# A change to a kernel

A Trainium2 kernel in raw Bass. Each change is traced through the code before it is run; then its result is given, and at the end why.

## The inputs

From the reference program:

~~~python
D_MODEL = 1024
BATCH = 1
SEQ = 256
DEPTH = 2
HEAD_DIM = 64
A_HEADS = 8
A_KV = 2
B_HEADS = 8
B_KV = 2
C_HEADS = 16
D_FF = 2816
GRID_W = 64
Q_BLOCK = 128
WINDOW = 128
NA_KH = 8
NA_KW = 16
ROPE_THETA = 10000.0
EPS = 1e-6
EVEN_IN = (A_HEADS + 2 * A_KV + B_HEADS + 2 * B_KV) * HEAD_DIM
EVEN_OUT = (A_HEADS + B_HEADS) * HEAD_DIM
ODD_IN = 3 * C_HEADS * HEAD_DIM
ODD_OUT = C_HEADS * HEAD_DIM
NEG_INF = -1e30
DEPTH_2 = 1
N_META = 16
BLK = 128
META_BLK = BLK
MLA_HEADS = 6
MLA_Q_RANK = 256
MLA_KV_RANK = 128
MLA_NOPE = 64
MLA_ROPE = 32
MLA_V = 64
DIFF_HEADS = 4
DIFF_QK = 32
DIFF_V = 2 * DIFF_QK
SWA_HEADS = 6
SWA_KV_HEADS = 2
SWA_HD = 64
REL_BUCKETS = 32
REL_MAX_DIST = 128
N_BIAS_HEADS = DIFF_HEADS + SWA_HEADS
D_FF_2 = -(-(8 * D_MODEL) // (3 * 256)) * 256
NEG_INF_2 = -1e30
D_IN = sum(IN_WIDTHS)
IN_OFFSETS = tuple(sum(IN_WIDTHS[:i + 1]) for i in range(len(IN_WIDTHS) - 1))
D_MIX = MLA_HEADS * MLA_V + DIFF_HEADS * DIFF_V + SWA_HEADS * SWA_HD
def setup_inputs(seed=0):
    out = dict(first_inputs(seed))
    for name, value in second_inputs(seed + 1).items():
        if name != "x":
            out[name + "_2"] = value
    return out
def setup_inputs(seed=0):
    import zlib
    import numpy as np
    out = dict(_drawn_inputs(seed))
    spreads = {}
    factors = {'a_q_norm': 5.744,
     'a_k_norm': 6.304,
     'b_sink': 8.0,
     'c_rel_bias': 2.761,
     'attn_norm_2': 3.943,
     'mla_q_norm_2': 8.0,
     'mla_kv_norm_2': 8.0,
     'diff_lambda_2': 64.0,
     'diff_subln_2': 39.177,
     'swa_sinks_2': 43.236,
     'ffn_norm_2': 4.041,
     'final_norm_2': 8.119}
    for name, (base, spread) in spreads.items():
        noise = np.random.default_rng([zlib.crc32(name.encode()), seed]).standard_normal(out[name].shape)
        drawn = base * np.exp(spread * noise) if base else spread * noise
        out[name] = __import__('jax').numpy.asarray(drawn.astype(out[name].dtype))
    for name, factor in factors.items():
        out[name] = (out[name] * factor).astype(out[name].dtype)
    return out
~~~

## The kernel

This version passes the check below. Parts that the changes do not touch are left out, as marked.

~~~python
import math
from contextlib import ExitStack
import numpy as np
import concourse.bass as bass
from concourse import mybir
F32 = mybir.dt.float32
F32R = mybir.dt.float32r
ACT = mybir.ActivationFunctionType
ALU = mybir.AluOpType
AX = mybir.AxisListType
P = 128
D = 1024
SEQ = 256
TT = SEQ // P
KT = D // P
FF = 2816
FT = FF // P
RING = 6
# ... lines 19 to 24 stand in the diff
KH, KW = 8, 16
META = 16
KEYS2 = SEQ + META
KEY_AT = (0, P + META)
META_AT = P
SEEN = (P + META, KEYS2)
NEG = -1e30
THETA = 10000.0
# ... lines 33 to 41 left out
ODD_GROUPS = [(c, 512) for c in range(2 * D, ODD_IN, 512)]
PAIRS = 8
# ... lines 44 to 57 left out
MROWS = 64
# ... lines 59 to 108 left out
def constants():
    parts = constant_parts()
# ... lines 111 to 120 left out
STEPS = [("ffn", 3 * FT), ("even", 12), ("out", KT), ("ffn", 3 * FT), ("ffn", 3 * FT), ("odd", 24),
         ("out", KT), ("ffn", 3 * FT), ("second", IN2_BLOCKS), ("out", KT), ("ffn", 3 * FT)]
FIRST = [sum(n for _, n in STEPS[:i]) for i in range(len(STEPS))]
BLOCKS = sum(n for _, n in STEPS)
# ... lines 125 to 149 left out
        at = [h in z for z in SWA_PAIRS].index(True)
# ... lines 151 to 157 left out
EVEN_U, ODD_U, SECOND_U = make_units()
# ... lines 159 to 164 left out
PAIR_NO, BANK_NO = {}, {}
# ... lines 166 to 198 left out
def build(nc, a, out):
    ctx = ExitStack()
    with ctx:
        def sb(name, shape, dt=F32):
            return ctx.enter_context(nc.sbuf_tensor("sb_" + name, shape, dt))
        def sem(name):
            return ctx.enter_context(nc.semaphore(name))
        w_raw = sb("w_raw", [P, RING, BLK])
        w_hi = sb("w_hi", [P, RING, BLK], F32R)
        w_lo = sb("w_lo", [P, RING, BLK], F32R)
# ... lines 209 to 221 left out
        small = sb("small", [P, 640])
# ... lines 223 to 232 left out
        gain_last = qt[:, 0:4, :].rearrange("p a c -> p (a c)")
# ... lines 234 to 240 left out
        gu = ctx.enter_context(nc.psum_tensor("gu", [P, 2, 2, 512], F32))
# ... lines 242 to 254 left out
        xn = flat[:, 3584:3584 + TT * D].rearrange("p (t c) -> p t c", t=TT)
# ... lines 256 to 266 left out
        inner_sq = flat[:, 0:2048].rearrange("p (b c) -> p b c", b=4)
# ... lines 268 to 291 left out
            return x[:, 2 * b:2 * b + 2, :].rearrange("p k c -> p (k c)")
        meta_x, meta_xn = mwork[:, 0:D], mwork[:, D:2 * D]
        sq_sum, mean_sq, rstd = small[:, 0:24], small[:, 24:48], small[:, 48:72]
        hsum, hmean, hrstd = small[:, 72:104], small[:, 104:136], small[:, 136:168]
        neg_max, p_sum, e_sink, p_rcp = (
            small[:, c:c + TT * N_PB].rearrange("p (b t) -> p b t", b=N_PB) for c in range(460, 460 + 4 * TT * N_PB, TT * N_PB))
        sinks, neg_sinks = small[:, 184:198], small[:, 200:214]
# ... lines 299 to 305 stand in the diff
        q_gain_col, q_gain_swap = small[:, 448:449], small[:, 449:450]
        cq_gain_col, ckv_gain_col = small[:, 456:458], small[:, 458:459]
        r_square, r_scale = small[:, 452:454], small[:, 454:456]
        k_gain, sub_gain = head_gain[:, 0:HD], head_gain[:, HD:2 * HD]
        loaded = [sem(f"loaded{i}") for i in range(RING)]
        gain_rows_loaded, gain_turned, gain_ready = sem("gain_rows_loaded"), sem("gain_turned"), sem("gain_ready")
        gains_loaded, ones_set = sem("gains_loaded"), sem("ones_set")
        bias_loaded = [sem(f"bias_loaded{i}") for i in range(N_BT)]
        x_loaded, consts_loaded, stored, dist_stored = sem("x_loaded"), sem("consts_loaded"), sem("stored"), sem("dist_stored")
        hi_done, lo_done, block_used = sem("hi_done"), sem("lo_done"), sem("block_used")
        squares, pool_step, rstd_ready, xn_ready = sem("squares"), sem("pool_step"), sem("rstd_ready"), sem("xn_ready")
        x_turned, h_hi, h_split, x_updated = sem("x_turned"), sem("h_hi"), sem("h_split"), sem("x_updated")
# ... lines 318 to 323 stand in the diff
        k_turned, k_copied, chunk_ready = sem("k_turned"), sem("k_copied"), sem("chunk_ready")
        latent_scaled, rot_copied, diff_scaled, diff_turned = sem("latent_scaled"), sem("rot_copied"), sem("diff_scaled"), sem("diff_turned")
        rot_half, w_qb_loaded = sem("rot_half"), sem("w_qb_loaded")
        meta_squares, meta_rstd, meta_xn_ready, meta_turned = sem("meta_squares"), sem("meta_rstd"), sem("meta_xn_ready"), sem("meta_turned")
        meta_hi, meta_split, out_squares, out_rstd = sem("meta_hi"), sem("meta_split"), sem("out_squares"), sem("out_rstd")
        half_copied, gu_summed, tanh_done, gated_ready = sem("half_copied"), sem("gu_summed"), sem("tanh_done"), sem("gated_ready")
        hidden_ready, hidden_hi, hidden_split = sem("hidden_ready"), sem("hidden_hi"), sem("hidden_split")
        y_first, dve_step, y_bank = sem("y_first"), sem("dve_step"), sem("y_bank")
        proj_ready, head_sums, head_rstd, prep_done = sem("proj_ready"), sem("head_sums"), sem("head_rstd"), sem("prep_done")
        meta_ready, job_done, job_copied = sem("meta_ready"), sem("job_done"), sem("job_copied")
        meta_exchanged, tile_out = sem("meta_exchanged"), sem("tile_out")
        scores_ready, max_ready, exp_ready = sem("scores_ready"), sem("max_ready"), sem("exp_ready")
        probs_ready, probs_turned, probs_t_ready = sem("probs_ready"), sem("probs_turned"), sem("probs_t_ready")
        pv_done, out_hi, out_split = sem("pv_done"), sem("out_hi"), sem("out_split")
        last_gain_loaded = sem("last_gain_loaded")
        q_table_loaded, even_row_made, even_row_copied = sem("q_table_loaded"), sem("even_row_made"), sem("even_row_copied")
        raw_copied, swapped, q_half, q_ready = sem("raw_copied"), sem("swapped"), sem("q_half"), sem("q_ready")
        keys_squared = sem("keys_squared")
        qk_ready, odd_row_made, odd_row_copied = sem("qk_ready"), sem("odd_row_made"), sem("odd_row_copied")
        near_gathered, near_loaded, near_masked, near_stored = sem("near_gathered"), sem("near_loaded"), sem("near_masked"), sem("near_stored")
        lam_sums, lam_exp, dist_done, dist_ready = sem("lam_sums"), sem("lam_exp"), sem("dist_done"), sem("dist_ready")
        tables_ready, diff_hi, diff_split = sem("tables_ready"), sem("diff_hi"), sem("diff_split")
        row_made, row_copied, scaled = sem("row_made"), sem("row_copied"), sem("scaled")
        expanded, ident_loaded = sem("expanded"), sem("ident_loaded")
        diff_copied, latent_made = sem("diff_copied"), sem("latent_made")
        latent_copied, latent_loaded = sem("latent_copied"), sem("latent_loaded")
# ... lines 350 to 388 left out
        def _(sp):
            def load(n, slot, src, width):
                if not isinstance(n, int) or n >= RING:
                    sp.wait_ge(lo_done, n - RING + 1)
                dst = w_raw[:, slot, 0:width[0] * width[1]].rearrange("p (k c) -> p k c", k=width[0])
                sp.dma_start(dst, src).then_inc(loaded[slot], 16)
# ... lines 395 to 422 left out
            for t in range(TT):
                sp.dma_start(x_rows[:, t, :], a["x"][0, t * P:(t + 1) * P, :]).then_inc(x_loaded, 16)
            for step in PLAN:
                if step[0] == "ffn":
                    ffn_loads(FIRST[step[1]], *FFN_W[step[2]])
                if step[0] == "mix":
# ... lines 429 to 439 left out
                    if step[2] == "second":
# ... lines 441 to 452 left out
                        for h0, h1 in SWA_PAIRS:
                            if h1 - h0 == 1:
                                load(n, n % RING, w_in_v[:, :, IN2_SQ + HD * h0:IN2_SQ + HD * h0 + P], (KT, P))
                            else:
                                sp.wait_ge(lo_done, n - RING + 1)
                                dst = w_raw[:, n % RING, :].rearrange("p (k c) -> p k c", k=KT)
                                for i, h in enumerate((h0, h1)):
                                    c0 = IN2_SQ + HD * h
                                    sp.dma_start(dst[:, :, HD * i:HD * i + HD], w_in_v[:, :, c0:c0 + HD]).then_inc(loaded[n % RING], 16)
# ... lines 462 to 466 left out
                    if step[2] == "odd":
                        for pair in range(PAIRS):
                            for c0 in (pair * P, D + pair * P):
                                load(n, n % RING, w_in_v[:, :, c0:c0 + P], (KT, P))
                                n += 1
                    for k in OUT_ORDER[step[2]]:
                        load(n, n % RING, w_out[k * P:(k + 1) * P, :].rearrange("p (k c) -> p k c", k=1), (1, D))
                        n += 1
# ... lines 475 to 481 stand in the diff
        def _(pool):
            steps = [0]
            def chain(ins):
                steps[0] += 1
                ins.then_inc(pool_step, 1)
                pool.wait_ge(pool_step, steps[0])
            def sum_inner_squares():
                acc = sq_acc[:, 1, :]
                pool.wait_ge(inner_squares, 2)
                chain(nc.gpsimd.tensor_tensor(acc, inner_sq[:, 0, :], inner_sq[:, 1, :], ALU.add))
                pool.wait_ge(inner_squares, 3)
                chain(nc.gpsimd.tensor_tensor(acc, acc, inner_sq[:, 2, :], ALU.add))
                pool.wait_ge(inner_squares, 4)
                chain(nc.gpsimd.tensor_tensor(acc, acc, inner_sq[:, 3, :], ALU.add))
                nc.gpsimd.tensor_tensor(acc[:, 0:SEQ], acc[:, 0:SEQ], acc[:, SEQ:2 * SEQ], ALU.add).then_inc(inner_added, 1)
            def power(dst, src, rows=P):
                return nc.gpsimd.tensor_tensor(dst, src, minus_half[0:rows, :].broadcast_to([rows, src.shape[1]]), ALU.pow)
            def norm_rstd(j):
                i, c = INDEX[j], RSTD_COL[j]
                if j == 0:
                    pool.wait_ge(row_squares, TT)
                    chain(nc.gpsimd.tensor_scalar(mean_sq[:, c:c + TT], sq_sum[:, c:c + TT], 1.0 / D, EPS, ALU.mult, ALU.add))
                    power(rstd[:, c:c + TT], mean_sq[:, c:c + TT]).then_inc(rstd_ready, 1)
# ... lines 505 to 518 left out
                power(rstd[:, c:c + TT], mean_sq[:, c:c + TT]).then_inc(rstd_ready, 1)
            def rows_rstd(done, count, rows, c, sem_out):
                pool.wait_ge(done, count)
                chain(nc.gpsimd.tensor_scalar(mean_sq[0:rows, c:c + 1], sq_sum[0:rows, c:c + 1], 1.0 / D, EPS, ALU.mult, ALU.add))
                power(rstd[0:rows, c:c + 1], mean_sq[0:rows, c:c + 1], rows).then_inc(sem_out, 1)
            def head_norm(count, c0, c1, width, rows=P):
                pool.wait_ge(head_sums, count)
# ... lines 526 to 566 left out
            def axial_keys():
# ... lines 568 to 571 left out
                parts = lambda z: z.rearrange("p (h a c) -> p h a c", h=2, a=2)
# ... lines 573 to 607 left out
            def near_table():
# ... lines 609 to 615 left out
                for g in range(2):
# ... lines 617 to 624 left out
                    for r in range(0, 4 * n_rows, 2):
                        nc.gpsimd.tensor_tensor(rows[:, r:r + 2], rows[:, r:r + 2], mask, ALU.add).then_inc(near_masked, 1)
# ... lines 627 to 633 left out
            def load_constants():
# ... lines 635 to 652 left out
                pool.dma_start(gain_meta, a["attn_norm_2"][0][None, :].broadcast_to([META, D])).then_inc(consts_loaded, 16)
# ... lines 654 to 714 left out
                    head_norm(6, 0, 2, 256)
                    head_norm(7, 2, 4, 128)
                    head_norm(8, 4, 5, 128, MROWS)
                    scale_latents()
                    turn_key_rows()
                    load_biases(BIASES["second"][0] + N_BT + 3, N_BIAS - N_BT - 3)
                    head_norm(9, 8, 16, HD)
# ... lines 722 to 729 stand in the diff
            def split_hi(n, slot, loads, w=BLK, first=False):
                act.wait_ge(loaded[slot], 16 * loads)
                if not first:
                    act.wait_ge(block_used, n - RING + 1)
                nc.scalar.activation(w_hi[:, slot, 0:w], w_raw[:, slot, 0:w], ACT.Copy).then_inc(hi_done, 1)
            def split_any(n):
                if n < BLOCKS:
                    split_hi(n, n % RING, loads_of(n), WIDTH_OF[n], n < RING)
            def norm(j):
                i, g = INDEX[j], GAIN_COL[j]
                if j == 0:
                    c = RSTD_COL[0]
                    def squares_of(t):
                        nc.scalar.activation(xn[:, t, :], x_rows[:, t, :], ACT.Square, accum_out=sq_sum[:, c + t:c + t + 1]).then_inc(row_squares, 1)
                    def gained(b):
                        act.wait_ge(x_turned, b + 1)
                        for e in range(2):
                            k = 2 * b + e
                            nc.scalar.activation(act_t[:, k, 0:SEQ], y[:, b, e * SEQ:(e + 1) * SEQ], ACT.Copy, scale=gain_t[:, g + k:g + k + 1]).then_inc(h_hi, 1)
# ... lines 749 to 764 left out
                for b in range(4):
                    act.wait_ge(x_updated, 4 * i + b + 1)
                    for k in (2 * b, 2 * b + 1):
                        nc.scalar.activation(act_t[:, k, 0:SEQ], x[:, k, :], ACT.Copy, scale=gain_t[:, g + k:g + k + 1]).then_inc(h_hi, 1)
                    nc.scalar.activation(x_sq[:, b, :], x_bank(b), ACT.Square).then_inc(squares, 1)
                if j == 7:
                    g6 = GAIN_COL[INNER]
                    for b in range(4):
                        for c, k in enumerate((2 * b, 2 * b + 1)):
                            ins = nc.scalar.activation(inner_sq[:, b, c * SEQ:(c + 1) * SEQ], x[:, k, :], ACT.Square, scale=gain_t[:, g6 + k:g6 + k + 1])
                        ins.then_inc(inner_squares, 1)
            def meta_square():
                act.wait_ge(consts_loaded, 16 * N_CONSTS)
                c = RSTD_COL[META_NORM]
                nc.scalar.activation(meta_xn[0:META, :], meta_x[0:META, :], ACT.Square, accum_out=sq_sum[0:META, c:c + 1]).then_inc(meta_squares, 1)
            def meta_to_hi():
                act.wait_ge(meta_turned, 1)
                src = y[:, 2, 0:KT * META].rearrange("p (k c) -> p k c", k=KT)
                for d in range(2):
                    ins = nc.scalar.activation(meta_v[:, :, d, d, :], src, ACT.Copy)
                ins.then_inc(meta_hi, 1)
            def final_norm():
                c = RSTD_COL[FINAL]
                act.wait_ge(y_first, 1)
                nc.scalar.activation(xn[:, 0, :], y[:, 0:2, :].rearrange("p h c -> p (h c)"), ACT.Square,
                                     accum_out=sq_sum[:, c:c + 1]).then_inc(out_squares, 1)
                act.wait_ge(y_first, 2)
                nc.scalar.activation(inner_sq[:, 0, :], y[:, 2, :], ACT.Square, scale=D ** -0.5, accum_out=last_means[:, 0:1]).then_inc(last_squares, 1)
                act.wait_ge(block_used, BLOCKS)
# ... lines 794 to 802 stand in the diff
            def tanh(tile, b):
                act.wait_ge(scaled, tile * 2 + 1)
                nc.scalar.activation(tanhs[:, b, :], sums[:, b, 0, :], ACT.Tanh, scale=0.5).then_inc(tanh_done, 1)
            def hidden_to_hi(tile, n_free, b, h=None):
                act.wait_ge(hidden_ready, tile + 1)
                if n_free is not None:
                    act.wait_ge(block_used, n_free + 1)
                nc.scalar.activation(hid_t[:, b if h is None else h, 0, :], hidden[:, b, :], ACT.Copy).then_inc(hidden_hi, 1)
            def ffn(n0, tile0):
# ... lines 812 to 815 left out
                nc.scalar.activation(rstd_row, y[:, 0, 0:SEQ], ACT.Copy).then_inc(row_copied, 1)
# ... lines 817 to 855 left out
            def exp(un):
# ... lines 857 to 859 left out
                if plain:
                    act.wait_ge(head_rstd, 2 + un.out[0])
                    scales = query_scale(un)
                    for t in range(TT):
                        ins = nc.scalar.activation(prob[:, b, t, 0:SEQ], gu[:, un.u % 2, 0, t * SEQ:(t + 1) * SEQ], ACT.Exp,
                                                   scale=scales[:, t:t + 1], bias=neg_max[:, b, t:t + 1], accum_out=p_sum[:, b, t:t + 1])
                    ins.then_inc(exp_ready, 1)
                    return
                for t in range(TT):
                    w = width_of(un, t)
                    ins = nc.scalar.activation(prob[:, b, t, 0:w], prob[:, b, t, 0:w], ACT.Exp,
                                               bias=neg_max[:, b, t:t + 1], accum_out=p_sum[:, b, t:t + 1])
# ... lines 872 to 874 left out
            def copy_probs(un):
# ... lines 876 to 882 left out
                ins = nc.scalar.activation(prob_t[:, un.t % 2, 0:w], y[:, turn_bank(un), 0:w], ACT.Copy)
                if un.diff:
                    ins = nc.scalar.activation(prob_t[0:META, un.t % 2, 2 * SEQ:], y[0:META, 1 - turn_bank(un), 0:SEQ], ACT.Copy)
                ins.then_inc(probs_t_ready, 1)
            def finish_unit(un):
                if un.diff:
                    act.wait_ge(pv_done, un.t + 1)
                    h = un.diff[0]
                    dst = work[:, :, S_DO + HD * h:S_DO + HD * h + HD]
                    nc.scalar.activation(dst, y[:, 2 + out_bank(un), 0:P].rearrange("p (t c) -> p t c", t=TT), ACT.Copy).then_inc(diff_copied, 1)
                elif un.u in PAIR_NO:
                    act.wait_ge(pv_done, un.t + 1)
# ... lines 895 to 904 stand in the diff
                    if j >= 0:
                        copy_probs(ODD_U[2 * j])
                        copy_probs(ODD_U[2 * j + 1])
                    if -1 <= j < PAIRS - 1:
                        exp(ODD_U[2 * j + 2])
                        exp(ODD_U[2 * j + 3])
                    if j < PAIRS - 2:
                        split_any(n + 1)
                        n += 2
                finish_unit(ODD_U[-1])
                return n
            def latent_copy(step):
                act.wait_ge(latent_made, step + 1)
                bank = gu[:, latent_bank(step), 1, :]
                if step == 0:
                    for k in range(2):
                        ins = nc.scalar.activation(q_latent[:, k * SEQ:(k + 1) * SEQ], bank[:, k * SEQ:(k + 1) * SEQ], ACT.Copy,
                                                   scale=cq_gain_col[:, k:k + 1])
                elif step == 1:
                    ins = nc.scalar.activation(kv_latent, bank[:, 0:KEYS2], ACT.Copy, scale=ckv_gain_col)
                elif step == 2:
                    ins = nc.scalar.activation(kt[:, 6, :], bank[:, 0:KEYS2], ACT.Copy)
# ... lines 927 to 940 left out
            def second_mix(n0):
# ... lines 942 to 948 left out
                act.wait_ge(block_used, n0 + 4)
# ... lines 950 to 957 left out
                nc.scalar.activation(row6, y[:, 0, SEQ:2 * SEQ], ACT.Copy).then_inc(rows_copied, 1)
                split(5)
                for c in range(2):
                    act.wait_ge(k_turned, c + 1)
                    nc.scalar.activation(kt[:, c, :], y[:, 2 + c, 0:KEYS2], ACT.Copy).then_inc(k_copied, 1)
# ... lines 963 to 966 left out
                for j, pair in enumerate(SECOND_PAIRS):
# ... lines 968 to 971 left out
                    if j == 1:
                        act.wait_ge(block_used, n0 + 10)
# ... lines 974 to 976 left out
                        nc.scalar.activation(wcol(1, S_CQ, 416), gu[:, 1, 1, 0:416], ACT.Copy, scale=over_rms[1]).then_inc(tile_out, 1)
                        act.wait_ge(meta_ready, 3)
                        nc.scalar.activation(wcol(0, S_CQ, 416), gu[:, 0, 1, 0:416], ACT.Copy, scale=over_rms[0]).then_inc(proj_ready, 1)
                    if j == 2:
                        act.wait_ge(block_used, n0 + 12)
# ... lines 982 to 985 left out
                    if j == 3:
                        act.wait_ge(k_turned, 3)
                        nc.scalar.activation(kt[:, 2, :], gu[:, 1, 1, 0:KEYS2], ACT.Copy).then_inc(k_copied, 1)
# ... lines 989 to 998 left out
                    if j == 6:
                        for i in range(2):
                            act.wait_ge(diff_turned, i + 1)
                            nc.scalar.activation(out_pair("second", 3 + i)[:, 0:SEQ], y[:, diff_bank(i), 0:SEQ], ACT.Copy).then_inc(diff_hi, 1)
# ... lines 1003 to 1005 left out
                    if j == 1:
# ... lines 1007 to 1012 left out
                        nc.scalar.activation(mwork[0:MROWS, M_SQ:M_SQ + P], mwork[0:MROWS, M_CKV:M_CKV + P], ACT.Square,
                                             accum_out=hsum[0:MROWS, 4:5]).then_inc(head_sums, 1)
# ... lines 1015 to 1022 left out
            def even_mix(n0):
# ... lines 1024 to 1029 left out
                act.wait_ge(block_used, n0 + 2)
# ... lines 1031 to 1034 left out
                nc.scalar.activation(row6, y[:, 0, 0:SEQ], ACT.Copy).then_inc(even_row_copied, 1)
# ... lines 1036 to 1039 left out
                act.wait_ge(block_used, n0 + 4)
# ... lines 1041 to 1043 left out
                def raw(c):
                    act.wait_ge(block_used, n0 + 4 + c + 1)
# ... lines 1046 to 1053 left out
                def keys(i):
# ... lines 1055 to 1057 left out
                    nc.scalar.activation(kt[:, at:at + 2, 0:SEQ], key_bank(i).rearrange("p (a c) -> p a c", a=2), ACT.Copy).then_inc(job_copied, 1)
# ... lines 1059 to 1086 left out
            def mix(kind, n0):
# ... lines 1088 to 1097 left out
                for j, (c0, w) in enumerate(groups):
# ... lines 1099 to 1103 left out
                    act.wait_ge(block_used, n0 + 4 * j + 4)
# ... lines 1105 to 1108 left out
                    if kind == "odd" and j == 0:
                        act.wait_ge(odd_row_made, 1)
                        nc.scalar.activation(row6, y[:, 0, 0:SEQ], ACT.Copy).then_inc(odd_row_copied, 1)
# ... lines 1112 to 1137 left out
        def _(dve):
            steps = [0]
            def chain(ins):
                steps[0] += 1
                ins.then_inc(dve_step, 1)
                dve.wait_ge(dve_step, steps[0])
# ... lines 1144 to 1147 left out
            def split_any(n):
                if n < BLOCKS:
                    split_lo(n, n % RING, WIDTH_OF[n])
# ... lines 1151 to 1159 left out
            def to_x(version, b, scale):
# ... lines 1161 to 1163 left out
                else:
                    if b < 3:
                        dve.wait_ge(y_bank, 3 * (version - 1) + b + 1)
                    else:
                        dve.wait_ge(block_used, BLOCKS_BEFORE[version])
# ... lines 1169 to 1204 left out
            def add_squares(j):
# ... lines 1206 to 1212 left out
                nc.vector.tensor_tensor(acc[:, 0:SEQ], acc[:, 0:SEQ], acc[:, SEQ:2 * SEQ], ALU.add).then_inc(sums_added, 1)
            def mean_of(j):
# ... lines 1215 to 1220 left out
                else:
                    ins = nc.vector.tensor_scalar(mean_sq[:, c:c + TT], y[:, 0, 0:TT], 1.0 / D, EPS, ALU.mult, ALU.add)
# ... lines 1223 to 1230 left out
            def meta_norm():
                dve.wait_ge(meta_rstd, 1)
                c = RSTD_COL[META_NORM]
                nc.vector.scalar_tensor_tensor(out=meta_xn[0:META, :], in0=meta_x[0:META, :], scalar=rstd[0:META, c:c + 1],
# ... lines 1235 to 1237 left out
                src = y[:, 2, 0:KT * META].rearrange("p (k c) -> p k c", k=KT)
                for d in range(2):
                    ins = nc.vector.tensor_tensor(meta_v[:, :, d, 1 - d, :], src, meta_v[:, :, d, d, :].bitcast(F32), ALU.subtract)
                ins.then_inc(meta_split, 1)
            def final_norm():
                dve.wait_ge(last_gain_loaded, 16)
                c = RSTD_COL[FINAL]
                dve.wait_ge(out_rstd, 1)
                nc.vector.scalar_tensor_tensor(out=xn[:, 0, :], in0=y[:, 0:2, :].rearrange("p h c -> p (h c)"),
                                               scalar=rstd[:, c:c + 1], in1=gain_last, op0=ALU.mult, op1=ALU.mult).then_inc(xn_ready, 1)
# ... lines 1248 to 1257 stand in the diff
            def over_rms_of(tile, b, w):
                dve.wait_ge(gu_summed, tile * 2 + (w + 1))
                nc.vector.tensor_tensor(sums[:, b, w, :], sums[:, b, w, :], rstd_row, ALU.mult).then_inc(scaled, 1)
            def gate(tile, b):
                dve.wait_ge(tanh_done, tile + 1)
                nc.vector.scalar_tensor_tensor(out=gated[:, b, :], in0=tanhs[:, b, :], scalar=1.0, in1=sums[:, b, 0, :],
                                               op0=ALU.add, op1=ALU.mult).then_inc(gated_ready, 1)
# ... lines 1265 to 1331 left out
            def head_sums_of(c0, n, s0):
                sums_v = hsum[:, s0:s0 + TT * n].rearrange("p (t h) -> p t h", t=TT)
                nc.vector.tensor_reduce(sums_v, heads_of(c0, n), AX.X, ALU.add).then_inc(head_sums, 1)
# ... lines 1335 to 1340 left out
            def even_groups(n0):
# ... lines 1342 to 1351 left out
                def turn_query(c):
# ... lines 1353 to 1361 left out
                    nc.vector.tensor_tensor(qt[:, (c + 4) % 8, :], work[:, 0, E_Q1:E_Q1 + SEQ], work[:, 0, E_Q2:E_Q2 + SEQ],
                                            ALU.add).then_inc(q_ready, 1)
# ... lines 1364 to 1407 left out
            def chunk_out(c, n0):
                dve.wait_ge(block_used, n0 + CHUNK_BLOCK[c] + 1)
                nc.vector.scalar_tensor_tensor(out=qt[:, c, :], in0=gu[:, CHUNK_BANK[c], 1, 0:SEQ], scalar=(DQK if c < 2 else HD) ** -0.5,
                                               in1=row7, op0=ALU.mult, op1=ALU.mult).then_inc(chunk_ready, 1)
            def turn_rot(i):
# ... lines 1413 to 1418 left out
                nc.vector.tensor_tensor(qt[0:rows, 8 + i, :], tmp[:, 0:SEQ], tmp[:, SEQ:], ALU.add).then_inc(rot_copied, 1)
# ... lines 1420 to 1426 left out
            def second_mix(n0):
                def split(m):
                    split_any(n0 + AHEAD + m)
                def add_metas(i):
                    parts = [[(1, M_DK, 512, y[:, 1, :])], [(2, M_CKV + 96, 64, gu[:, 1, 1, 416:480]), (3, M_CKV, 96, gu[:, 0, 1, 416:512])],
                             [(4, M_SK, 256, gu[:, 0, 1, 0:256])]][i]
                    for done, c0, w, src in parts:
                        dve.wait_ge(meta_exchanged, done)
                        z = mwork[0:MROWS, c0:c0 + w]
                        nc.vector.tensor_tensor(z, src[0:MROWS, :], z, ALU.add).then_inc(meta_ready, 1)
# ... lines 1437 to 1527 left out
            def normalise(un):
# ... lines 1529 to 1536 left out
                if un.diff and un.diff[1]:
                    chain(nc.vector.tensor_scalar(p_rcp[:, b, :], p_rcp[:, b, :], lam, None, ALU.mult))
                    for t in range(TT):
                        w = width_of(un, t)
                        ins = nc.vector.scalar_tensor_tensor(out=prob[:, b, t, 0:w], in0=prob[:, b, t, 0:w], scalar=p_rcp[:, b, t:t + 1],
                                                             in1=prob[:, (b - 1) % N_PB, t, 0:w], op0=ALU.mult, op1=ALU.add)
# ... lines 1543 to 1550 left out
            def pair_lo(un):
                dve.wait_ge(out_hi, PAIR_NO[un.u] + 1)
                dst = out_of(un)
                nc.vector.tensor_tensor(dst[:, SEQ:], y[:, 2 + out_bank(un), 0:SEQ], dst[:, 0:SEQ].bitcast(F32),
                                        ALU.subtract).then_inc(out_split, 1)
            def to_heads(c, n0):
                dve.wait_ge(block_used, n0 + 9 + c)
                dst = (qt if c % 2 == 0 else kt)[:, c // 2, 0:SEQ]
                nc.vector.scalar_tensor_tensor(out=dst, in0=gu[:, c % 2, 1, 0:SEQ], scalar=HD ** -0.5 if c % 2 == 0 else 1.0,
                                               in1=row6, op0=ALU.mult, op1=ALU.mult).then_inc(qk_ready, 1)
# ... lines 1561 to 1571 stand in the diff
                        for un in ODD_U[2 * j + 2:2 * j + 4]:
                            normalise(un)
                    if j == PAIRS - 2:
                        split_any(n)
                        n += 1
                    if j < PAIRS - 2:
                        to_heads(2 * j + 5, n0)
                        split_any(n + 1)
                        n += 2
                pair_lo(ODD_U[-1])
                return n
            diff_out = work[:, :, S_DO:S_DO + DIFF_H * HD].rearrange("p t (h c) -> p t h c", c=HD)
            def diff_sums():
# ... lines 1585 to 1589 left out
                nc.vector.tensor_reduce(hsum[:, 8:16].rearrange("p (t h) -> p t h", t=TT), tmp, AX.X, ALU.add).then_inc(head_sums, 1)
# ... lines 1591 to 1605 left out
            def sinks_lambda_distances():
# ... lines 1607 to 1610 left out
                nc.vector.tensor_reduce(lam_s, lam_prod.rearrange("p (a c) -> p a c", a=2), AX.X, ALU.add).then_inc(lam_sums, 1)
# ... lines 1612 to 1642 left out
            scale = 1.0
            for step in PLAN:
# ... lines 1645 to 1663 left out
                if step[0] == "ffn":
                    ffn(FIRST[step[1]], FT * step[2])
                    scale = 0.5
                if step[0] == "mix":
                    mix(step[2], FIRST[step[1]])
                    scale = 1.0
            final_norm()
        @block.tensor
        def _(pe):
# ... lines 1673 to 1699 left out
            def first_tile(n, j):
                i = INDEX[j]
                for k in range(KT):
                    pe.wait_ge(h_split, 8 * i + k + 1)
                    for w in range(2):
# ... lines 1705 to 1707 left out
                        cols = slice(k * P, (k + 1) * P)
                        parts = [(w_hi, 2 * SEQ), (w_lo, SEQ)]
# ... lines 1710 to 1714 left out
                        if k == KT - 1:
                            ins.then_inc(block_used, 1)
            def opening_tile():
# ... lines 1718 to 1722 left out
                def low(w, ks):
# ... lines 1724 to 1726 left out
                    if k == KT - 1:
                        ins.then_inc(block_used, 1)
# ... lines 1729 to 1735 left out
            def gate_up(n, slot, tile, b, between=None, at=0):
                for w in range(2):
# ... lines 1738 to 1741 left out
                    for k in range(KT):
                        if between and (w, k) == (at, KT - 2):
                            between()
                        cols = slice(k * P, (k + 1) * P)
                        parts = [(w_hi, 2 * SEQ), (w_lo, SEQ)]
# ... lines 1747 to 1751 left out
                    ins.then_inc(block_used, 1)
            def cols_block(n, slot, rhs_hi, rhs_lo, first):
                s = slot % RING
                pe.wait_ge(lo_done, n + 1)
                for b in range(4):
                    for c in range(2):
                        cols = slice((2 * b + c) * P, (2 * b + c + 1) * P)
# ... lines 1759 to 1761 left out
                ins.then_inc(block_used, 1)
# ... lines 1763 to 1769 left out
            def half_block(n, kind, at, banks):
# ... lines 1771 to 1774 left out
                for b in banks:
                    for c in range(2):
                        cols = slice((2 * b + c) * P, (2 * b + c + 1) * P)
# ... lines 1778 to 1780 left out
                if banks[-1] == 3:
                    ins.then_inc(block_used, 1)
            def last_cols(n, parts, order, done, kind="ffn"):
                waited = []
                for f, b in order:
# ... lines 1786 to 1791 left out
                    last = f == len(parts) - 1
                    for c in range(2):
                        cols = slice((2 * b + c) * P, (2 * b + c + 1) * P)
                        for i, (part, rhs) in enumerate(((w_hi, rhs_hi), (w_hi, rhs_lo), (w_lo, rhs_hi))):
                            ins = nc.tensor.matmul(mixed(kind, b)[:, c * SEQ:(c + 1) * SEQ], part[:, s, cols], rhs,
                                                   start=False, stop=(last and i == 2), skip_group_check=True)
                    if last and b < 3:
                        ins.then_inc(y_bank, 1)
                    if b == 3:
                        ins.then_inc(block_used, 1)
            def last_rows(n, parts, done):
                for t in range(TT):
                    tok = slice(t * P, (t + 1) * P)
                    for f, (lhs_hi, lhs_lo) in enumerate(parts):
                        s = (n + f) % RING
                        if t == 0:
                            done(f)
                            pe.wait_ge(lo_done, n + f + 1)
                        last = f == len(parts) - 1
                        for i, (lhs, part) in enumerate(((lhs_hi, w_hi), (lhs_hi, w_lo), (lhs_lo, w_hi))):
                            for h in range(2 if t == 0 else 1):
                                ins = nc.tensor.matmul(y[:, 2 * t + h, :], lhs[:, tok], part[:, s, h * 512:(h + 1) * 512],
                                                       start=False, stop=(last and i == 2), skip_group_check=True)
                        if last:
                            ins.then_inc(y_first, 1)
                for f, (lhs_hi, lhs_lo) in enumerate(parts):
                    s = (n + f) % RING
                    for i, (lhs, part) in enumerate(((lhs_hi, w_hi), (lhs_hi, w_lo), (lhs_lo, w_hi))):
                        ins = nc.tensor.matmul(y[:, 3, :], lhs[:, P:2 * P], part[:, s, 512:1024],
                                               start=False, stop=(f == len(parts) - 1 and i == 2), skip_group_check=True)
                    ins.then_inc(block_used, 1)
            def rows_block(n, slot, lhs_hi, lhs_lo):
                s = slot % RING
                pe.wait_ge(lo_done, n + 1)
                for t in range(TT):
                    tok = slice(t * P, (t + 1) * P)
                    for i, (lhs, part) in enumerate(((lhs_hi, w_hi), (lhs_hi, w_lo), (lhs_lo, w_hi))):
                        for h in range(2):
                            ins = nc.tensor.matmul(y[:, 2 * t + h, :], lhs[:, tok], part[:, s, h * 512:(h + 1) * 512],
                                                   start=False, stop=False, skip_group_check=True)
                ins.then_inc(block_used, 1)
            def add_x():
                for t in range(TT):
                    for h in range(2):
                        for c in range(4):
                            nc.tensor.matmul(y[:, 2 * t + h, c * P:(c + 1) * P], x[:, 4 * h + c, t * P:(t + 1) * P], ident,
                                             start=(c == 0), stop=False, is_transpose=True, skip_group_check=True)
            def ffn(n0, tile0, j):
# ... lines 1840 to 1885 left out
                parts = [(hid_t[:, h, 0, :], hid_t[:, h, 1, :]) for h in (1, 0, 2)]
                done = lambda f: pe.wait_ge(hidden_split, tile0 + FT - 3 + f + 1)
# ... lines 1888 to 1891 left out
            def project(kind, n0, j):
                _, groups, _, _, g0 = MIX[kind]
                for g, (c0, w) in enumerate(groups):
                    if g >= 2:
                        pe.wait_ge(proj_ready, g0 + g - 1)
                    for q in range(4):
# ... lines 1898 to 1910 left out
                        ins.then_inc(block_used, 1)
# ... lines 1912 to 1920 left out
            def second_rows(n0, first, blocks, w, tokens, metas, free=(), meta_free=()):
# ... lines 1922 to 1924 left out
                for q in range(blocks):
# ... lines 1926 to 1950 left out
                    ins.then_inc(block_used, 1)
                    yield q
            def second_chunk(c, n0):
# ... lines 1954 to 1964 left out
                for k in range(KT):
                    cols = slice(k * P, (k + 1) * P)
# ... lines 1967 to 1970 left out
                ins.then_inc(block_used, 1)
# ... lines 1972 to 2020 left out
            def second_values(j):
# ... lines 2022 to 2036 left out
                for c, q0, at in ((0, 0, 0), (1, P, SEQ)):
                    for un in units:
                        half = slice(HD * un.out[1], HD * un.out[1] + HD)
                        nc.tensor.matmul(y[half, 2 + out_bank(un), q0:SEQ], values_of(un, c), prob_t[:, un.t % 2, at:at + SEQ - q0],
                                         start=(c == 0), stop=False, skip_group_check=True)
                for un in units:
                    half = slice(HD * un.out[1], HD * un.out[1] + HD)
                    rows = slice(32 * un.out[1], 32 * un.out[1] + META)
                    nc.tensor.matmul(y[half, 2 + out_bank(un), 0:SEQ], values_of(un, 2, rows), prob_t[rows, :, 3 * P:4 * P],
                                     start=False, stop=True, skip_group_check=True).then_inc(pv_done, 1)
            def latent(step):
                bank = gu[:, latent_bank(step), 1, :]
# ... lines 2049 to 2087 left out
            def odd_chunk(c, n0):
                n = n0 + 8 + c
                s = n % RING
                pe.wait_ge(lo_done, n + 1)
                if c < 2:
                    pe.wait_ge(proj_ready, MIX["odd"][4] + c + 1)
                else:
                    pe.wait_ge(qk_ready, c - 1)
                for k in range(KT):
                    cols = slice(k * P, (k + 1) * P)
                    hi, lo = act_t[:, k, 0:SEQ], act_t[:, k, SEQ:]
                    for i, (part, rhs) in enumerate(((w_hi, hi), (w_hi, lo), (w_lo, hi))):
                        ins = nc.tensor.matmul(gu[:, c % 2, 1, 0:SEQ], part[:, s, cols], rhs,
                                               start=(k == 0 and i == 0), stop=(k == KT - 1 and i == 2))
                ins.then_inc(block_used, 1)
            def pair_scores(units):
# ... lines 2104 to 2109 left out
                for t in range(TT):
                    for un in units:
                        rows = slice(un.base, un.base + un.rows)
                        ins = nc.tensor.matmul(gu[:, un.u % 2, 0, t * SEQ:(t + 1) * SEQ], qt[rows, un.q, t * P:(t + 1) * P],
                                               kt[rows, un.k, 0:SEQ], start=(t == 0), stop=True, skip_group_check=True)
# ... lines 2115 to 2125 left out
            def pair_values(units):
# ... lines 2127 to 2129 left out
                for c in range(2):
                    for un in units:
                        half = un.out[1]
                        ins = nc.tensor.matmul(y[HD * half:HD * half + HD, 2 + out_bank(un), 0:SEQ], values_of(un, c),
                                               prob_t[:, un.t % 2, c * SEQ:(c + 1) * SEQ], start=(c == 0), stop=(c == 1))
                        if c == 1:
                            ins.then_inc(pv_done, 1)
# ... lines 2137 to 2146 stand in the diff
                    if j == PAIRS - 2:
                        half_block(n0 + 24, "odd", 0, (0, 1))
                        half_block(n0 + 24, "odd", 1, (0, 1))
                    if j == PAIRS - 1:
                        half_block(n0 + 24, "odd", 3, (0, 1))
                        half_block(n0 + 24, "odd", 4, (0, 1))
                    if j >= 0:
                        for un in pair(j):
                            pair_turn(un)
                    if j < PAIRS - 2:
                        odd_chunk(2 * j + 5, n0)
                    if j == PAIRS - 2:
                        half_block(n0 + 24, "odd", 2, (0, 1))
                half_block(n0 + 24, "odd", 5, (0, 1))
                pair_values(pair(PAIRS - 1))
            def even_rows(n0, g):
                for q in range(2):
# ... lines 2164 to 2166 left out
                    for kk in range(4):
# ... lines 2168 to 2176 left out
                        if kk == 3:
                            ins.then_inc(block_used, 1)
# ... lines 2179 to 2192 left out
            def even_query(c, n0, between=None):
# ... lines 2194 to 2200 left out
                for k in range(KT):
                    if between and k == KT // 2:
                        between()
                    cols = slice(k * P, (k + 1) * P)
# ... lines 2205 to 2208 left out
                ins.then_inc(block_used, 1)
# ... lines 2210 to 2231 left out
            def even_mix(n0):
# ... lines 2233 to 2249 left out
                for j in range(PAIRS):
# ... lines 2251 to 2262 left out
                    if j == 5:
                        pe.wait_ge(raw_copied, PAIRS)
                        half_block(n0 + 12, "even", 0, (0,))
                        half_block(n0 + 12, "even", 1, (0,))
                        pe.wait_ge(q_ready, PAIRS)
# ... lines 2268 to 2282 left out
            for un in ALL_UNITS:
                if un.u == DIFF_BEFORE:
                    for pair in range(2):
                        bank = BANK_NO["turned", pair] % 2
                        diff_bank_wait[pair] = last_user[bank]
# ... lines 2288 to 2290 left out
                bank = out_bank(un)
                waits = []
                if un.u not in PAIR_NO and bank in last_user:
                    waits.append(last_user[bank])
# ... lines 2295 to 2426 left out
~~~

## The check

Each version is built for the chip and then run in the instruction-level simulator with its race detector on. The run must end, and the outputs must be finite and agree with the reference within bounds. A version can fail by a data race, a semaphore race, a deadlock, NaN or inf, wrong values, a read of memory that it has not written, or a refusal by the build. The simulator fills memory that was never written with NaN and refuses most reads of bytes that still belong to an earlier tile.

## Change 1, to the kernel above

~~~diff
--- before.py
+++ after.py
@@ -19,6 +19,7 @@
 BLK = 1024
 AHEAD = 5
 EPS = 1e-6
+LOW = 384
 HD = 64
 GRID_W = 64
 ROWS = SEQ // GRID_W
@@ -299,7 +300,7 @@
         lam_e, lam = small[:, 216:218], small[:, 218:219]
         lam_s = small[:, 220:222]
         minus_half = small[:, 222:223]
-        last_means = small[:, 214:216]
+        last_means, mean_rest = small[:, 214:216], small[:, 450:451]
         meta_prob = small[:, 512:640].rearrange("p (b h t c) -> p b h t c", b=2, h=2, t=TT)
         lam_in = small[:, 224:352]
         lam_prod = small[:, 352:416]
@@ -318,6 +319,7 @@
         inner_squares, inner_added = sem("inner_squares"), sem("inner_added")
         row_squares = sem("row_squares")
         sums_added, sums_made, mean_ready = sem("sums_added"), sem("sums_made"), sem("mean_ready")
+        last_mean = sem("last_mean")
         last_squares, last_gained, low_ready, high_ready, low_stored = (
             sem("last_squares"), sem("last_gained"), sem("low_ready"), sem("high_ready"), sem("low_stored"))
         rows_made, rows_copied, x_scaled = sem("rows_made"), sem("rows_copied"), sem("x_scaled")
@@ -475,7 +477,7 @@
             sp.wait_ge(xn_ready, 1)
             sp.dma_start(out[0, 0:P, :], xn[:, 0, :]).then_inc(stored, 16)
             sp.wait_ge(high_ready, 1)
-            sp.dma_start(out[0, P:2 * P, 512:1024], xn[:, 1, 512:1024]).then_inc(stored, 16)
+            sp.dma_start(out[0, P:2 * P, LOW:D], xn[:, 1, LOW:D]).then_inc(stored, 16)
             sp.wait_ge(stored, 16 * 2)
             sp.wait_ge(low_stored, 16)
         @block.gpsimd
@@ -722,8 +724,7 @@
             pool.dma_start(gain_last, a["final_norm_2"][None, :].broadcast_to([P, D])).then_inc(last_gain_loaded, 16)
             c = RSTD_COL[FINAL]
             rows_rstd(out_squares, 1, P, c, out_rstd)
-            pool.wait_ge(last_squares, 2)
-            chain(nc.gpsimd.tensor_scalar(mean_sq[:, c + 1:c + 2], last_means[:, 0:1], last_means[:, 1:2], EPS, ALU.add, ALU.add))
+            pool.wait_ge(last_mean, 1)
             power(rstd[:, c + 1:c + 2], mean_sq[:, c + 1:c + 2]).then_inc(out_rstd, 1)
         @block.scalar
         def _(act):
@@ -794,9 +795,9 @@
                 nc.scalar.activation(inner_sq[:, 1, :], y[:, 3, :], ACT.Square, scale=D ** -0.5, accum_out=last_means[:, 1:2]).then_inc(last_squares, 1)
                 act.wait_ge(out_rstd, 2)
                 act.wait_ge(last_gained, 1)
-                nc.scalar.activation(xn[:, 1, 0:512], xn[:, 1, 0:512], ACT.Copy, scale=rstd[:, c + 1:c + 2]).then_inc(low_ready, 1)
+                nc.scalar.activation(xn[:, 1, 0:LOW], xn[:, 1, 0:LOW], ACT.Copy, scale=rstd[:, c + 1:c + 2]).then_inc(low_ready, 1)
                 act.wait_ge(low_ready, 1)
-                act.dma_start(out[0, P:2 * P, 0:512], xn[:, 1, 0:512]).then_inc(low_stored, 16)
+                act.dma_start(out[0, P:2 * P, 0:LOW], xn[:, 1, 0:LOW]).then_inc(low_stored, 16)
             def copy_half(n, b, w):
                 act.wait_ge(block_used, n + 1)
                 nc.scalar.activation(halves[:, b, w, :], gu[:, b, w, SEQ:2 * SEQ], ACT.Copy).then_inc(half_copied, 1)
@@ -895,10 +896,10 @@
                     nc.scalar.activation(out_of(un)[:, 0:SEQ], y[:, 2 + out_bank(un), 0:SEQ], ACT.Copy).then_inc(out_hi, 1)
             def odd_attention(n):
                 for j in range(-2, PAIRS):
+                    if j < PAIRS - 2:
+                        split_any(n)
                     if j >= 1:
                         finish_unit(ODD_U[2 * j - 1])
-                    if j < PAIRS - 2:
-                        split_any(n)
                     if j == PAIRS - 1:
                         split_any(n)
                         n += 1
@@ -1248,10 +1249,14 @@
                 for h in range(2):
                     cols = slice(h * 512, (h + 1) * 512)
                     dve.wait_ge(last_squares, h + 1)
+                    if h == 0:
+                        chain(nc.vector.tensor_scalar(mean_rest, last_means[:, 0:1], EPS, None, ALU.add))
+                    else:
+                        nc.vector.tensor_scalar(mean_sq[:, c + 1:c + 2], last_means[:, 1:2], mean_rest, None, ALU.add).then_inc(last_mean, 1)
                     nc.vector.tensor_tensor(xn[:, 1, cols], y[:, 2 + h, :], gain_last[:, cols], ALU.mult).then_inc(last_gained, 1)
                 dve.wait_ge(out_rstd, 2)
                 dve.wait_ge(last_gained, 2)
-                nc.vector.tensor_scalar(xn[:, 1, 512:1024], xn[:, 1, 512:1024], rstd[:, c + 1:c + 2], None, ALU.mult).then_inc(high_ready, 1)
+                nc.vector.tensor_scalar(xn[:, 1, LOW:D], xn[:, 1, LOW:D], rstd[:, c + 1:c + 2], None, ALU.mult).then_inc(high_ready, 1)
             def add_half(tile, b, w):
                 dve.wait_ge(half_copied, tile * 2 + (w + 1))
                 nc.vector.tensor_tensor(sums[:, b, w, :], gu[:, b, w, 0:SEQ], halves[:, b, w, :], ALU.add).then_inc(gu_summed, 1)
@@ -1561,11 +1566,11 @@
             def odd_attention(n0, n):
                 dve.wait_ge(odd_row_copied, 1)
                 for j in range(-2, PAIRS):
-                    if j >= 1:
-                        pair_lo(ODD_U[2 * j - 1])
                     if j < PAIRS - 2:
                         to_heads(2 * j + 4, n0)
                         split_any(n)
+                    if j >= 1:
+                        pair_lo(ODD_U[2 * j - 1])
                     if -1 <= j < PAIRS - 1:
                         for un in ODD_U[2 * j + 2:2 * j + 4]:
                             scores(un)
@@ -2137,10 +2142,10 @@
             def odd_attention(n0):
                 pair = lambda j: ODD_U[2 * j:2 * j + 2]
                 for j in range(-2, PAIRS):
+                    if j < PAIRS - 2:
+                        odd_chunk(2 * j + 4, n0)
                     if j >= 1:
                         pair_values(pair(j - 1))
-                    if j < PAIRS - 2:
-                        odd_chunk(2 * j + 4, n0)
                     if -1 <= j < PAIRS - 1:
                         pe.wait_ge(qk_ready, 2 * j + 4)
                         pair_scores(pair(j + 1))
~~~

### Trace

1. The diff, hunk by hunk.
- `LOW = 384` is added.
- `mean_rest = small[:, 450:451]` is a new column.
- New semaphore `last_mean`.
- SP: the second store covers `LOW:D` of `xn[:, 1, :]` and `out`, after `high_ready`.
- Pool: the wait on `last_squares` and the chained `tensor_scalar` go; `power` waits on `last_mean`.
- ACT `final_norm`: scale and store cover `0:LOW`.
- ACT `odd_attention`: `split_any(n)` moves before `finish_unit`.
- DVE `final_norm`: two new `tensor_scalar` instructions (`mean_rest`, `mean_sq[:, c+1]`); the last scale covers `LOW:D`.
- DVE `odd_attention`: `to_heads(2j+4)` and `split_any(n)` move before `pair_lo`.
- PE `odd_attention`: `odd_chunk(2j+4)` moves before `pair_values(pair(j-1))`.

2. Does column 450 overlap another name? The printed names near it are `lam_prod` 352:416, `q_gain_col` 448, `q_gain_swap` 449, `r_square` 452:454, `r_scale` 454:456, `cq_gain_col` 456:458, `ckv_gain_col` 458:459, and `neg_max` from 460. None covers 450. Two lines of that block (303 to 305 region) are not fully printed, so 416:448 is assumed to be their range only as far as the pattern suggests; no printed line claims 450.

3. The new mean. At h = 0, DVE waits `last_squares >= 1`, which ACT raises on the `accum_out=last_means[:, 0:1]` activation. DVE writes `mean_rest`, and `chain` raises `dve_step` and waits for it. At h = 1, DVE waits `last_squares >= 2`, reads `last_means[:, 1:2]` and the pointer scalar `mean_rest`. The Trainium skill, "VectorE: DVE Perf Modes", warns that a [P,1] value used by the next DVE op without a semaphore is read stale; the `chain` supplies that semaphore. The value is m0 + EPS + m1, the same sum as the removed Pool line. All operands are fp32 SBUF on 128 partitions from partition 0.

4. `last_mean` is raised once and waited once with value 1. Pool then reads `mean_sq[:, c+1]`. The removed `pool.wait_ge(last_squares, 2)` is implied, since `last_mean` follows DVE's own wait for 2. Could `out_rstd` reach its counts in another order? The first increment comes from `rows_rstd`; DVE waits `out_rstd >= 1` before `xn_ready` and before the h loop, so `last_mean`, and with it the second `power`, come after the first increment. No cycle arises: `rows_rstd` depends only on `out_squares`. Pool wrote column c of `mean_sq`, DVE writes c+1: separate bytes.

5. The split at 384. DVE writes `xn[:, 1, 0:512]` at h = 0 (`last_gained` 1) and `512:1024` at h = 1 (`last_gained` 2). ACT waits `last_gained >= 1` and scales 0:384 in place. Can the count 1 come from h = 1? Between the two `tensor_tensor` lines sits the wait on `last_squares` and the new instruction on a FIFO queue; that pairing is unchanged apart from one more instruction in between. DVE waits `last_gained >= 2`, which covers both writes, then scales 384:1024. The ranges 0:384 and 384:1024 are disjoint and cover D = 1024. The stores follow `low_ready` and `high_ready` and write disjoint DRAM columns. The PSUM reads of `y[:, 2+h]` remain after `last_squares >= h+1`, so ACT has left that bank.

6. Block numbers in the odd phase. `odd_chunk(c)` uses block n0+8+c, waits `lo_done >= n0+9+c` and `qk_ready >= c-1` for c ≥ 2, and writes `gu[:, c%2, 1]`. With `AHEAD = 5` and `RING = 6`, the ACT and DVE loop counter is consistent with n = n0+13+c for c = 2j+4: `split_hi(n)` waits `block_used >= n-5 = n0+8+c`, chunk c-1 finished. The start value of n is left out; it is tested at the end: j = -2..5 consumes 16 blocks, n0+13 to n0+28, then DVE splits n0+29 at j = 6, and PE uses `half_block` 0..4 (to n0+28) by j = 7 and 5 (n0+29) after. That matches.

7. Deadlock in the new order, trip j = 1 (c = 6). PE: `odd_chunk(6)` needs `lo_done >= n0+15` (block n0+14, split at j = -2 as n+1) and `qk_ready >= 5` (`to_heads(4)`, DVE trip 0). Then `pair_values(pair(0))`. ACT: `split_any(n0+19)` needs `block_used >= n0+14`, chunk 5 from PE trip 0, and the load, which needs `lo_done >= n0+14`, long done. Then `finish_unit(ODD_U[1])` waits `pv_done`. DVE: `to_heads(6)` needs `block_used >= n0+15`, PE's first act of trip 1, then the split needs ACT's first act of trip 1, then `pair_lo` needs `out_hi`. Each first act depends only on trip 0 or on another first act. `pair_values(pair(0))` needs `copy_probs` from ACT trip 0 and bank waits from earlier units. The chain is acyclic; the old order had more dependence, with `to_heads` behind `pair_lo`.

8. Trips j = -2, -1, 0 have no `j >= 1` part and trips 6, 7 have no `j < PAIRS - 2` part, so their order is unchanged. At j = 5, c = 14: `odd_chunk(14)` needs `lo_done >= n0+23` and `qk_ready >= 13`, both from earlier trips.

9. Lost ordering on PE: does `odd_chunk(2j+4)` now overwrite something that `pair_values`' waits protected? It writes `gu[:, 0, 1, 0:SEQ]`, a whole bank apart from the score banks `gu[:, u%2, 0]`. The last reader is `to_heads(2j+2)`, covered by `qk_ready >= 2j+3`. Its `start=True` clears only that bank. The accumulation groups in `y[:, 2+..]` open and close inside `pair_values`. The order of `block_used` increments is unchanged, as `pair_values` raises only `pv_done`.

10. Lost ordering on DVE: `to_heads(2j+4)` writes `qt[:, j+2]`, now before `pair_lo(2j-1)`. Readers of `qt[:, j+2]` are `pair_scores(pair(j+2))`, later. Earlier users of `qt` belong to the even layer, finished before trip -2. Could `out_of(un)` alias `qt`? Its definition is left out; in the old order `to_heads(2j+2)` already preceded `pair_lo(2j-1)`, and if they lay in `qt` by pair, outputs for pairs up to j-1 would lie behind the index j+2 written here. The reads are of different banks: `gu[:, 0, 1]` versus `y`.

11. Lost ordering on the splits. ACT writes `w_hi` slot (n0+17+2j)%6 after `block_used >= n-5`, the explicit release of that slot. SP reloads `w_raw` after `lo_done >= n-5`. DVE's `split_lo` body is left out; it comes after `to_heads(c)`, which waits `block_used >= n0+9+c`, above the n0+8+c needed for the slot. `finish_unit` and `pair_lo` keep their pair `out_hi`, and the bank `y[:, 2+out_bank]` is read by ACT then DVE in sequence.

12. Forecast. No printed line leaves a new access unordered, and the counts of every semaphore are unchanged apart from `last_mean` and one `dve_step`. The riskiest new access is `to_heads(2j+4)` and `odd_chunk(2j+4)` sharing `gu[:, 0, 1]` earlier in the trip, closed by `pe.wait_ge(qk_ready, c - 1)` and `dve.wait_ge(block_used, n0 + 9 + c)`; next is the `mean_rest` read, closed by `chain`. A residual risk lies in the unprinted waits of `pair_values` and `out_of`. The version is expected to pass.

Verdict before the run: it passes the check (chance of passing: 85 in 100).

### Result

The version passed the check. It also gave the right result on a Trainium2 chip.

## Why change 1 passed

A near version failed with a data race:

~~~text
PsumBankConflict: PSUM bank conflict (core 0): Activation READ(y) and the earlier DVE READ(y) both use PSUM bank 6, partitions 0-31, and nothing orders them: the earlier instruction is DVE instruction #1861 and engine Activation is only synchronized with DVE instructions through #1859.
Prior Instruction I-4746 : DVE TensorTensor wait:S[y_first]>=2 out=[dt.float32@sb_work_set+4608:[[7744, 128], [1, 512]]] in=[dt.float32@y_set+1024:[[2048, 128], [1, 512]], dt.float32@sb_qt_set:[[2816, 128], [1, 512]]] op=AluOpType.mult  update:S[last_gained]++1
[cut]
~~~

From that version to this one (the hunks that bear on the fault; 3 others are left out):

~~~diff
--- before.py
+++ after.py
@@ -793,8 +792,6 @@
                 act.wait_ge(y_first, 2)
                 nc.scalar.activation(inner_sq[:, 0, :], y[:, 2, :], ACT.Square, scale=D ** -0.5, accum_out=last_means[:, 0:1]).then_inc(last_squares, 1)
-                act.wait_ge(last_half, 1)
-                nc.scalar.activation(inner_sq[:, 1, 0:SEQ], y[:, 3, 0:SEQ], ACT.Square, scale=D ** -0.5, accum_out=last_means[:, 1:2]).then_inc(last_squares, 1)
                 act.wait_ge(block_used, BLOCKS)
-                nc.scalar.activation(inner_sq[:, 1, SEQ:], y[:, 3, SEQ:], ACT.Square, scale=D ** -0.5, accum_out=mean_end).then_inc(last_squares, 1)
+                nc.scalar.activation(inner_sq[:, 1, :], y[:, 3, :], ACT.Square, scale=D ** -0.5, accum_out=last_means[:, 1:2]).then_inc(last_squares, 1)
                 act.wait_ge(out_rstd, 2)
                 act.wait_ge(last_gained, 1)
@@ -1250,14 +1247,14 @@
                 nc.vector.scalar_tensor_tensor(out=xn[:, 0, :], in0=y[:, 0:2, :].rearrange("p h c -> p (h c)"),
                                                scalar=rstd[:, c:c + 1], in1=gain_last, op0=ALU.mult, op1=ALU.mult).then_inc(xn_ready, 1)
-                for done, count, bank, c0, w in ((y_first, 2, 2, 0, 512), (last_half, 1, 3, 0, SEQ), (block_used, BLOCKS, 3, SEQ, SEQ)):
-                    dve.wait_ge(done, count)
-                    at = (bank - 2) * 512 + c0
-                    nc.vector.tensor_tensor(xn[:, 1, at:at + w], y[:, bank, c0:c0 + w], gain_last[:, at:at + w], ALU.mult).then_inc(last_gained, 1)
-                dve.wait_ge(last_squares, 2)
-                chain(nc.vector.tensor_scalar(mean_rest, last_means[:, 0:1], last_means[:, 1:2], EPS, ALU.add, ALU.add))
-                dve.wait_ge(last_squares, 3)
-                nc.vector.tensor_scalar(mean_sq[:, c + 1:c + 2], mean_end, mean_rest, None, ALU.add).then_inc(last_mean, 1)
+                for h in range(2):
+                    cols = slice(h * 512, (h + 1) * 512)
+                    dve.wait_ge(last_squares, h + 1)
+                    if h == 0:
+                        chain(nc.vector.tensor_scalar(mean_rest, last_means[:, 0:1], EPS, None, ALU.add))
+                    else:
+                        nc.vector.tensor_scalar(mean_sq[:, c + 1:c + 2], last_means[:, 1:2], mean_rest, None, ALU.add).then_inc(last_mean, 1)
+                    nc.vector.tensor_tensor(xn[:, 1, cols], y[:, 2 + h, :], gain_last[:, cols], ALU.mult).then_inc(last_gained, 1)
                 dve.wait_ge(out_rstd, 2)
-                dve.wait_ge(last_gained, 3)
+                dve.wait_ge(last_gained, 2)
                 nc.vector.tensor_scalar(xn[:, 1, LOW:D], xn[:, 1, LOW:D], rstd[:, c + 1:c + 2], None, ALU.mult).then_inc(high_ready, 1)
             def add_half(tile, b, w):
~~~

The weakest place is the tail, where ScalarE and VectorE both read `y[:, 2, :]` and `y[:, 3, :]`. The rule comes from the Trainium skill, "PSUM — Partial Sum Buffer": two engines on one bank and quadrant at once collide, two reads included. The message agrees. Here `dve.wait_ge(last_squares, h + 1)` holds VectorE's gain multiply until ScalarE's `Square` of that bank has raised `last_squares`. The change left that wait first in the loop, so it also covers the new reads of `last_means`; `chain` covers `mean_rest`.

The near version replaced it with `dve.wait_ge(done, count)`, first on `(y_first, 2)`, the count that ScalarE also waits for. Both engines were released together. The message matches: I-4746 waits `S[y_first]>=2`, reads `y_set+1024` (2 × 512, `y[:, 2, :]`) and writes `+4608` (3584 + 1024, `xn[:, 1, 0:512]`). The Activation instruction is cut; it is likely the `Square` into `inner_sq[:, 0, :]`. The shared waits on `last_half` leave `y[:, 3, 0:SEQ]` equally unordered; no message shows that.

In the reordered odd loop, `pe.wait_ge(qk_ready, c - 1)` and `dve.wait_ge(block_used, n0 + 9 + c)` hand `gu[:, c % 2, 1]` back and forth. No run of a version without them is shown.

The trace in hindsight. Step 5 decided it: the reads "remain after `last_squares >= h+1`". Steps 7 and 9 cleared the reordering.

Step 2 is false in "not fully printed": all seven lines, `lam_e` to `lam_prod`, stand in the diff. Step 12 is false in "unchanged apart from `last_mean` and one `dve_step`": `pool_step` also loses one increment with the removed `chain`.

Step 6 inferred the start n0+13 and the block that `half_block` uses, and steps 7 and 11 build on it. Steps 9 to 11 rested on left-out code: the waits of `pair_values`, the definition of `out_of`, the values of `un.q` and the body of `split_lo`. The passing run settles those doubts and column 450 for this version.

To carry over. When waits around a PSUM bank that ScalarE and VectorE both read are edited, check that one reader waits for the other's completion, directly or through another engine (as VectorE does here by `out_rstd`, which Pool raises after ScalarE's `out_squares`); two waits on the same matmul count order neither reader against the other.
